# A change to a kernel

A Trainium2 kernel in Tile. Each change is traced through the code before it is run; then its result is given, and at the end why.

## The inputs

From the reference program:

~~~python
D_MODEL = 1024
BATCH = 1
SEQ = 2048
DEPTH = 1
N_META = 16
D_MIX = D_MODEL
GLA_HEADS = 4
GLA_DK = D_MIX // 4 // GLA_HEADS
GLA_DV = D_MIX // 2 // GLA_HEADS
GLA_RANK = 16
GLA_TAU = 16.0
GLA_CHUNK = 64
GLA_PAD = GLA_CHUNK - N_META
SWA_HEADS = 8
SWA_KV_HEADS = 2
SWA_GROUP = SWA_HEADS // SWA_KV_HEADS
SWA_HD = D_MIX // 2 // SWA_HEADS
SWA_WINDOW = 128
SWA_BLOCK = 128
ROPE_DIM = SWA_HD // 4
ROPE_THETA = 500000.0
D_FF = 4 * D_MODEL
EPS = 1e-5
IN_SIZES = (GLA_HEADS * GLA_DK,
            GLA_HEADS * GLA_DK,
            GLA_HEADS * GLA_DV,
            GLA_HEADS * GLA_DV,
            GLA_RANK,
            SWA_HEADS * SWA_HD,
            SWA_KV_HEADS * SWA_HD,
            SWA_KV_HEADS * SWA_HD)
D_IN = sum(IN_SIZES)
kernel_name = "hybrid_gla_swa_sink_meta_layer"
_drawn_inputs = setup_inputs
def setup_inputs(seed: int = 0) -> dict:
    key = jax.random.key(seed)
    ks = jax.random.split(key, 14)
    f32 = jnp.float32
    nrm = lambda k, shape, s: jax.random.normal(k, shape, f32) * s
    return {
        "x": nrm(ks[0], (BATCH, SEQ, D_MODEL), 1.0),
        "meta_tokens": nrm(ks[1], (N_META, D_MODEL), 1.0),
        "norm_mix_w": 1.0 + nrm(ks[2], (DEPTH, D_MODEL), 0.02),
        "w_in": nrm(ks[3], (DEPTH, D_MODEL, D_IN), D_MODEL ** -0.5),
        "w_gate_up": nrm(ks[4], (DEPTH, GLA_RANK, GLA_HEADS * GLA_DK), GLA_RANK ** -0.5),
        "b_gate": nrm(ks[5], (DEPTH, GLA_HEADS * GLA_DK), 0.1),
        "gla_norm_w": 1.0 + nrm(ks[6], (DEPTH, GLA_DV), 0.02),
        "sinks": nrm(ks[7], (DEPTH, SWA_HEADS), 1.0),
        "w_out": nrm(ks[8], (DEPTH, D_MIX, D_MODEL), D_MIX ** -0.5),
        "norm_ff_w": 1.0 + nrm(ks[9], (DEPTH, D_MODEL), 0.02),
        "w_ff1": nrm(ks[10], (DEPTH, D_MODEL, D_FF), D_MODEL ** -0.5),
        "w_ff2": nrm(ks[11], (DEPTH, D_FF, D_MODEL), D_FF ** -0.5),
        "final_norm_w": 1.0 + nrm(ks[12], (D_MODEL,), 0.02),
    }
def setup_inputs(seed=0):
    import zlib
    import numpy as np
    out = dict(_drawn_inputs(seed))
    spreads = {}
    factors = {'norm_mix_w': 3.112,
     'b_gate': 2.82,
     'gla_norm_w': 6.356,
     'sinks': 64.0,
     'norm_ff_w': 10.108,
     'final_norm_w': 8.265}
    for name, (base, spread) in spreads.items():
        noise = np.random.default_rng([zlib.crc32(name.encode()), seed]).standard_normal(out[name].shape)
        drawn = base * np.exp(spread * noise) if base else spread * noise
        out[name] = __import__('jax').numpy.asarray(drawn.astype(out[name].dtype))
    for name, factor in factors.items():
        out[name] = (out[name] * factor).astype(out[name].dtype)
    return out
~~~

## The kernel

This version passes the check below. Parts that the changes do not touch are left out, as marked.

~~~python
# ... lines 1 to 4 stand in the diff
from concourse import mybir
F32 = mybir.dt.float32
F32R = mybir.dt.float32r
U8 = mybir.dt.uint8
U32 = mybir.dt.uint32
AF = mybir.ActivationFunctionType
ALU = mybir.AluOpType
PSUM = bass.MemoryType.PSUM
DRAM = bass.MemoryType.DRAM
P = 128
D = 1024
L = 2048
KT = 8
NM = 16
NB = 512
TB = L // NB
# ... lines 21 to 24 left out
VH = 328
LEVELS = (64, 32, 16, 8, 4, 2, 1)
JOINT = 24
PLAIN = 32 - JOINT
GROUPS = [list(range(0, 8))] + ([list(range(8, PLAIN))] if PLAIN > 8 else [])
HALF_WAY = 3
# ... lines 31 to 36 stand in the diff
    def __init__(self, tc, a, out):
        self.tc, self.nc, self.a, self.out = tc, tc.nc, a, out
    def consts(self, cp):
# ... lines 40 to 42 left out
        self.nmix, self.nff, self.nfin = t[:, 0:8], t[:, 8:16], t[:, 16:24]
        self.sinks, self.hsel, self.gn, self.hmask = t[:, 24:32], t[:, 32:34], t[:, 34:35], t[:, 35:39]
        self.ones = cp.tile([P, P], F32, name="ones", tag="ones")
        nc.vector.memset(self.ones, 1.0)
# ... lines 47 to 50 left out
        ps = self.px.tile([P, NB], F32, name="warm", tag="sx")
        for _ in range(n):
# ... lines 53 to 74 left out
    def sumsq_add(self, src, acc, kt, n=NB, parts=P, fast=False):
        nc = self.nc
        if kt == 0:
            nc.scalar.activation(acc, src, AF.Square)
            return
        s = self.np_.tile([P, NB], F32, name="sq", tag="sq", bufs=3)[:parts, :n]
        nc.scalar.activation(s, src, AF.Square)
        (nc.vector if fast else nc.gpsimd).tensor_tensor(acc, acc, s, ALU.add)
    def rstd_bc(self, acc, n=NB, last=None):
        nc = self.nc
        ps = self.px.tile([P, NB], F32, name="psn", tag="sx")[:, :n]
        nc.tensor.matmul(ps, lhsT=self.ones, rhs=acc, start=True, stop=last is None)
        if last is not None:
            nc.tensor.matmul(ps, lhsT=self.ones, rhs=last, start=False, stop=True)
        return self.rsqrt_of(ps, n)
    def rsqrt_of(self, ps, n=NB):
        rb = self.np_.tile([P, NB], F32, name="rb", tag="rb", bufs=3)[:, :n]
        self.normed = self.rsqrt(self.np_, ps, n, 1.0 / D, rb), self.exped
        return rb
# ... lines 94 to 96 left out
        ps = self.px.tile([P, NB], F32, name="psn", tag="sx")[:n, :m]
        for j, acc in enumerate(accs):
            nc.tensor.matmul(ps[:, j : j + 1], lhsT=acc, rhs=self.ones[:, :1], start=True, stop=True)
        self.rsqrt(self.np_, ps, m, 1.0 / D, out, parts=n)
    def split_w(self, src, n=1024, key=None):
        nc, wp = self.nc, self.wp
        raw = wp.tile([P, 1024], F32, name="raw", tag="raw")[:, :n]
# ... lines 104 to 107 left out
        wh = wp.tile([P, 1024], F32R, name="wh", tag="wh")[:, :n]
        wl = wp.tile([P, 1024], F32R, name="wl", tag="wl")[:, :n]
# ... lines 110 to 112 left out
        if key not in self.low_at:
            nc.vector.tensor_tensor(wl, raw, wh.bitcast(F32), ALU.subtract)
            if key:
                at = self.low_at[key] = len(self.low_at)
                nc.sync.dma_start(out=self.lows[at, :, :n], in_=wl.bitcast(F32))
        return wh, wl
    def unit(self, name, dt=F32R, pool=None):
        pool = pool or self.ap_
        return pool.tile([P, 1024], dt, name=name, tag=pool.name)
# ... lines 122 to 124 left out
    def halves(self, name, dt, keep=None):
        rest = []
        def half():
            if not rest:
                t = self.unit(name, dt)
                if keep is not None:
                    keep.append(t)
                rest.extend((t[:, :NB], t[:, NB:]))
            return rest.pop(0)
        return half
# ... lines 135 to 139 left out
    def mm3(self, ps, wh, wl, ah, al, first, last, skip=False):
        nc = self.nc
        nc.tensor.matmul(ps, lhsT=wh, rhs=ah, start=first, stop=False, skip_group_check=skip)
        nc.tensor.matmul(ps, lhsT=wl, rhs=ah, start=False, stop=False, skip_group_check=skip)
        nc.tensor.matmul(ps, lhsT=wh, rhs=al, start=False, stop=last, skip_group_check=skip)
    def product(self, w, act, nk=KT, k0=0, n=NB, pool=None):
        wh, wl = w
        pool, tag = pool or (self.pd, "d")
        ps = pool.tile([P, NB], F32, name="psd", tag=tag)[:, :n]
# ... lines 149 to 193 left out
    def in_prep(self, blk, between=()):
        nc, a = self.nc, self.a
        acc = self.np_.tile([P, NB], F32, name="acc", tag="acc", bufs=2)
# ... lines 197 to 211 left out
        ps = self.pd.tile([P, NB], F32, name="psd", tag="d")[:, :48]
# ... lines 213 to 224 left out
        st = sp.tile([P, NB], F32, name="st", tag="st", bufs=3)
# ... lines 226 to 246 left out
            pt = self.px.tile([P, NB], F32, name="psn", tag="sx")
# ... lines 248 to 254 left out
        u, accs, rb, ws, xs = [[], []], [], [], [], {}
# ... lines 256 to 264 left out
            t = wp.tile([P, 768], F32, name="raw", tag="w0", bufs=4)
# ... lines 266 to 269 left out
            h = wp.tile([P, 768], F32R, name="wh", tag="h0", bufs=5)[:, :n]
            l = wp.tile([P, 768], F32R, name="wl", tag="l0", bufs=5)[:, :n]
# ... lines 272 to 283 left out
                accs.append(self.np_.tile([P, NB], F32, name="acc", tag="acc", bufs=2))
# ... lines 285 to 289 left out
        raw = {}
# ... lines 291 to 297 left out
        raw[1, 1] = load_w(2, 4)
# ... lines 299 to 303 left out
        raw[1] = raw[1, 1]
# ... lines 305 to 342 left out
    def in_proj(self, hf, sp, pools=None):
        nc, a = self.nc, self.a
        u, rb, accs, cs = [], [], [], []
# ... lines 346 to 390 left out
                    st = sp.tile([P, NB], F32, name="st", tag="st", bufs=3)[:, :VH]
# ... lines 392 to 396 left out
        first, last = range(F_Q, F_Q + 3), range(NFEAT - 3, NFEAT)
# ... lines 398 to 495 left out
        for _ in cover:
            pass
        later = [lambda f=f, v=v: f(v) for f in (rest(7, "12"), fourth, rest(5, "11")) for v in range(2)]
# ... lines 499 to 516 left out
        wh, wl = (self.wp.tile([P, 1024], F32R, name=n, tag=n)[:, : 2 * VH] for n in ("wh", "wl"))
# ... lines 518 to 586 left out
        def store(tok, ch, ps, other=None):
            st = sp.tile([P, NB], F32, name="st", tag="st", bufs=3)[:, :VH]
            if other is None:
                nc.scalar.activation(st, ps, AF.Copy, scale=rt[:, tok : tok + 1])
            else:
                STT(st, ps, rt[:, tok : tok + 1], other, ALU.mult, ALU.add)
            nc.sync.dma_start(out=self.vals[tok, :, ch * VH : (ch + 1) * VH], in_=st)
        order = [(p, i) for p in (1, 2, 6, 7, 4, 5, 3) for i in range(2)]
        at = 2
        def ahead(n):
            nonlocal at
            while at < min(n, len(order)):
                prepare(*order[at])
                at += 1
# ... lines 601 to 604 left out
        one, two, three = {}, {}, {}
# ... lines 606 to 663 left out
        wh = self.wp.tile([P, 1024], F32R, name="wh", tag="wh")
        wl = self.wp.tile([P, 1024], F32R, name="wl", tag="wl")
# ... lines 666 to 680 left out
        lo, up = slice(0, NB), slice(NB, 1024)
# ... lines 682 to 773 left out
        lo, up = slice(0, 64), slice(64, P)
# ... lines 775 to 780 left out
        h1 = kr[up, 2, cols].bitcast(F32)
# ... lines 782 to 792 left out
        blk, j = b // 4, b % 4
# ... lines 794 to 804 left out
        lo, up = slice(0, 64), slice(64, P)
# ... lines 806 to 828 left out
        for _ in range(START):
# ... lines 830 to 885 left out
        st = sp.tile([P, 8, 4], F32, name="sst", tag="sst", bufs=2)
# ... lines 887 to 895 left out
        hs = slice(4 * kv, 4 * kv + 4)
# ... lines 897 to 954 left out
        lo, up = slice(0, 64), slice(64, P)
# ... lines 956 to 986 left out
        ps = self.pd.tile([P, NB], F32, name="lr", tag="d")
# ... lines 988 to 995 left out
        ps = self.gpsum("z")
# ... lines 997 to 1004 left out
        at, n = 0, 512
# ... lines 1006 to 1025 left out
        ps = self.gpsum("kT")
# ... lines 1027 to 1033 left out
        ps = self.gpsum("kv")
# ... lines 1035 to 1049 left out
        wh = gp.tile([P, 256], F32R, name="wgh", tag="kT", bufs=1)
# ... lines 1051 to 1054 left out
        front, last = self.gla_front(gp, self.gla_gates(0, gp)), L // 256 - 1
# ... lines 1056 to 1071 left out
        for _ in gates:
# ... lines 1073 to 1099 left out
        for _ in outs:
# ... lines 1101 to 1115 left out
        for _ in gates:
# ... lines 1117 to 1125 left out
        ps = self.gpsum("lv")
# ... lines 1127 to 1172 left out
        ps = self.pd.tile([P, NB], F32, name="dg", tag="d")
# ... lines 1174 to 1223 left out
    def gla_out(self, b, gp, AT, qB, kT, v, eB):
# ... lines 1225 to 1232 left out
        st = gp.tile([P, 2, 4], F32, name="gst", tag="gst")
# ... lines 1234 to 1247 left out
        ps = self.outer(kT, v, P)
# ... lines 1249 to 1259 left out
        rf = r.rearrange("p a b -> p (a b)")
# ... lines 1261 to 1272 left out
    def load_mix(self, blks, mx, pool=None):
        nc = self.nc
        for i, blk in enumerate(blks):
# ... lines 1276 to 1278 left out
                t = self.wp.tile([P, 1024], F32, name="mx", tag="raw")
# ... lines 1280 to 1288 left out
    def start_mix(self, blks, pool=None):
        mx = []
        return self.load_mix(blks, mx, pool), mx
    def out_proj(self, blk, mx, halloc, acc, after=None, ws=()):
        nc, a = self.nc, self.a
        hs = []
        for m in range(KT):
            w = ws[m] if m < len(ws) else self.split_w(a["wo"][m].rearrange("p k c -> p (k c)"), key=("wo", m))
            h = halloc()
            nc.sync.dma_start(out=h, in_=a["x"][blk, :, m, :])
            ps = yield from self.product(w, lambda k: mx[k])
            nc.vector.tensor_tensor(h, h, ps, ALU.add)
            self.sumsq_add(h, acc, m, fast=True)
            hs.append(h)
            if after:
                after(m, h)
            yield
        return hs
    def acc_tile(self):
        return self.np_.tile([P, NB], F32, name="acc", tag="acc", bufs=2)
    def trunk(self, blk, ahead_of, hid_unit, last):
        nc, a = self.nc, self.a
        ahead, mx = self.ahead or self.start_mix([blk])
        for _ in ahead:
            pass
        self.ahead = None
        acc = self.acc_tile()
        units = []
        def keep(m, h):
            nc.sync.dma_start(out=self.hmid[blk, :, m, :], in_=h)
        hs = yield from self.out_proj(blk, mx[0], self.halves("h", F32, units), acc, keep)
        f = []
        for m in range(KT):
            f.append(self.pair("f"))
# ... lines 1323 to 1336 stand in the diff
                self.rms.append(rb[0])
            r = self.np_.tile([P, NB], F32, name="fr", tag="sq", bufs=3)
            nc.vector.scalar_tensor_tensor(r, ps, 0.0, rb[0], ALU.max, ALU.mult)
            nc.scalar.activation(r, r, AF.Square)
            t = hid_unit(ff)
            h, l = t[:, :NB], t[:, NB:]
            nc.scalar.activation(h, r, AF.Copy)
            nc.vector.tensor_tensor(l, r, h.bitcast(F32), ALU.subtract)
            if last and ff in groups[0]:
                nc.sync.dma_start(out=self.held[ff], in_=t.bitcast(F32))
# ... lines 1347 to 1359 stand in the diff
            for m in range(KT):
                w = self.split_w(lambda t: self.w2_load(t, group, m), len(group) * P, ("w2", g, m))
                ps = yield from self.product(w, lambda k: hid[group[k]], len(group))
                nc.vector.tensor_tensor(hs[m], hs[m], ps, ALU.add)
                if g == len(groups) - 1:
                    if m % 2:
                        nc.sync.dma_start(out=self.hpart[blk, :, m - 1 : m + 1, :], in_=two(units[m // 2]))
                    if not last and m >= 2:
# ... lines 1368 to 1375 stand in the diff
        for g, group in enumerate(groups):
            until = group[-1] + 2 if g < len(groups) - 1 else group[-1] + 1
            while done < until:
                yield from up(done)
# ... lines 1380 to 1402 stand in the diff
        wl = self.wp.tile([P, 1024], F32R, name="wl", tag="wl")
        nc.scalar.activation(wh, src, AF.Copy)
        return (wh, wl), lambda: nc.vector.tensor_tensor(wl, src, wh.bitcast(F32), ALU.subtract)
    def w2_load(self, t, group, m):
        at = 0
        while at < len(group):
            k = group[at] % 8
            n = min(8 - k, len(group) - at)
            src = self.a["w2"][group[at] // 8, m, :, k : k + n, :].rearrange("p k c -> p (k c)")
# ... lines 1412 to 1429 stand in the diff
            self.nc.sync.dma_start(out=u.bitcast(F32), in_=self.held[len(hid)])
            hid.append((u[:, :NB], u[:, NB:]))
    def normed_tile(self, t, u, rb):
        for k in range(2):
            h = t[:, k * NB : (k + 1) * NB]
            m = 2 * u + k
            self.nc.vector.scalar_tensor_tensor(h, h, self.nff[:, m : m + 1], rb, ALU.mult, ALU.mult)
    def stage(self, blks, ax, hb, pq, spots):
        nc = self.nc
        ops = {n: [] for n in range(1, 8)}
        hu = [[], []]
        st = dict(blks=blks, ax=ax, hb=hb, pq=pq, ops=ops, hu=hu, rb=[])
        def op_hi(n, src):
            h, l = self.unit("oh", F32R, spots[n].pop(0)), self.unit("ol", F32R, spots[n].pop(0))
            nc.scalar.activation(h, src, AF.Copy)
            for c in (slice(0, NB), slice(NB, 1024)):
                ops[n].append((h[:, c], l[:, c]))
            return lambda: nc.vector.tensor_tensor(l, src, h.bitcast(F32), ALU.subtract)
        def normed(j, u):
            self.normed_tile(hu[j][u], u, st["rb"][j])
# ... lines 1450 to 1509 stand in the diff
            self.w2_load(raw, GROUPS[0], m)
        else:
            self.nc.sync.dma_start(out=raw, in_=self.a["wo"][m].rearrange("p k c -> p (k c)"))
    def cov_low(self, st, m):
        wl = st.setdefault("cov_wl", {})[m] = self.wp.tile([P, 1024], F32R, name="wl", tag="wl")
        if m > 1:
            at = self.low_at[("w2", 0, m) if st["tail"] else ("wo", m)]
            self.nc.sync.dma_start(out=wl.bitcast(F32), in_=self.lows[at])
        return wl
    def cov_split(self, st, m):
        nc = self.nc
        wh = self.wp.tile([P, 1024], F32R, name="wh", tag="wh")
        wl = st.get("cov_wl", {}).pop(m, None) or self.cov_low(st, m)
        st["cov_wl"].pop(m, None)
        raw = st["cov_raw"].pop(m)
        nc.scalar.activation(wh, raw, AF.Copy)
# ... lines 1526 to 1572 stand in the diff
        nc, a = self.nc, self.a
        tail, blks, ax, hb, pq = (st[n] for n in ("tail", "blks", "ax", "hb", "pq"))
        hu, rb, ops, op_hi, normed = (st[n] for n in ("hu", "rb", "ops", "op_hi", "normed"))
# ... lines 1576 to 1581 stand in the diff
        def raw_tile(name):
            return self.wp.tile([P, 1024], F32, name=name, tag="raw")
        def w_load(j, i):
# ... lines 1585 to 1588 left out
        def hi_a(j):
            w, W[j]["lo_a"] = w_hi(W[j]["r0"])
# ... lines 1591 to 1612 left out
        lows = {}
        def hi(n, u, src):
            lows[n, u] = op_hi(n, src)
        b11, b21, b12, b22 = hu[0][:2], hu[0][2:], hu[1][:2], hu[1][2:]
        t1 = [None, None]
# ... lines 1618 to 1620 left out
        def sum_2(u):
            TT(b11[u], b22[u], t1[u], ALU.subtract)
            hi(6, u, b11[u])
        def sum_3(u):
            TT(b12[u], b22[u], b12[u], ALU.subtract)
        def sum_4(u):
            TT(b21[u], b21[u], b11[u], ALU.subtract)
        add_up = lambda: (sums(0), sum_d(0))
        now = 0
        chain = [
            (1.23, 0, lambda: sum_1(0)),
            (1.23, 0, lambda: sum_2(0)),
            (1.23, 0, lambda: sum_1(1)),
            (1.23, 0, lambda: sum_2(1)),
            (1.23, 6, lambda: lows[6, 0]()),
            (1.23, 6, lambda: lows[6, 1]()),
            (0, 0, lambda: hi(5, 0, t1[0])),
            (1.23, 0, lambda: sum_3(0)),
            (1.23, 5, lambda: lows[5, 0]()),
            (0, 0, lambda: hi(5, 1, t1[1])),
            (1.23, 0, lambda: sum_3(1)),
            (1.23, 5, lambda: lows[5, 1]()),
            (1.23, 0, lambda: sum_4(0)),
            (1.23, 0, lambda: sum_4(1)),
            (0, 0, lambda: hi_a(0), 10),
            (1.23, 1, lambda: W[0]["lo_a"]()),
            (2.8, 0, add_up, 12),
            (0, 0, lambda: hi_b(0)),
            (1.23, 6, lambda: W[0]["lo_b"]()),
            (0, 0, lambda: hi(7, 0, b12[0]), 16),
            (0, 0, lambda: hi(7, 1, b12[1])),
            (0, 0, lambda: hi_c(0)),
            (1.23, 7, lambda: lows[7, 0]()),
            (1.23, 5, lambda: W[0]["lo_c"]()),
            (1.23, 7, lambda: lows[7, 1]()),
            (0, 0, lambda: hi_d(0), 17),
            (0, 0, lambda: hi(4, 0, b21[0])),
            (0.69, 8, lambda: W[0]["lo_d"]()),
            (0, 0, lambda: hi(4, 1, b21[1]), 18),
            (1.23, 4, lambda: lows[4, 0]()),
            (1.23, 4, lambda: lows[4, 1]()),
            (0, 0, lambda: hi(3, 0, b22[0]), 19),
            (0, 0, lambda: hi(3, 1, b22[1])),
# ... lines 1664 to 1677 stand in the diff
            budget += us
            while chain and budget >= chain[0][0] and (len(chain[0]) < 4 or now >= chain[0][3]):
                cost, _, fn = chain.pop(0)[:3]
                budget -= cost
                fn()
# ... lines 1683 to 1698 stand in the diff
            if i % 2 == 0:
                if i // 2 + 1 < 8:
                    self.cov_split(st, i // 2 + 1)
                if i // 2 + 2 < 8 and i // 2 + 2 not in st["cov_raw"]:
# ... lines 1703 to 1752 stand in the diff
                c = slice(k * P, (k + 1) * P)
                self.mm3(ps, wh[:, c], wl[:, c], h, l, first and k == 0, k == 3, True)
# ... lines 1755 to 1757 left out
        def bank(i):
            pool, tag = ((self.pd, "d"), (pq, "q"))[i]
# ... lines 1760 to 1775 left out
        def close_2(o):
            TT(o["u2"], o["c11"], o["t5"], ALU.add)
            o["t4"], _ = self.pair("t4", F32)
            TT(o["t4"], o["s"], o["u2"], ALU.subtract)
        if tail:
            W2 = Second(self, ax, hb, pq, ((0, 1, 2, 3), (4, 5, 6)), 0, 0, hops, (self.hres[0], self.hres[1]))
            W2.add_last()
# ... lines 1783 to 1790 stand in the diff
            mids = old is not None and old["j"] < full
            for slot, (n, b) in enumerate(((1, "b0"), (6, "b1"), (2, "b0"), (5, "b2"), (7, "b1"), (4, "b3"), (3, "b2"))):
                if n in (5, 4):
                    o[b] = bank(n == 4)
                todo = plan[min(j, 1)][slot] if nxt else ""
# ... lines 1796 to 1798 left out
                if mids and slot == 2:
                    to_ops(old, ((0, "c00"), (1, "s"), (2, "c11")))
                if mids and slot == 3:
# ... lines 1802 to 1855 left out
                if slot == 5:
# ... lines 1857 to 1859 left out
                if "c" in todo:
                    hi_c(j + 1)
# ... lines 1862 to 1869 stand in the diff
        close_0(old)
        W2.prepare_lo(1)
        while later:
            later.pop(0)()
        if not tail:
            to_ops(old, ((1, "s"), (2, "c11")))
            W2.job(0, lambda: (close_1(old), to_ops(old, ((4, "t5"), (6, "t3")))), front=True)
# ... lines 1877 to 1886 stand in the diff
    def last_down(self, blks, hs, units, hid, ws, rest, pq):
        nc = self.nc
        pools = ((self.pd, "d"), (pq, "q"))
        def final(nb, c, acc, sq=None):
            n = c.stop - c.start
            rf = self.rstd_bc(acc[:, c], n, sq)
            yield
            for m in (0, 1, 4, 5):
                h = units[nb][m % 2][m // 4].rearrange("p (two c) -> p two c", two=2)[:, :, c]
                o = self.unit("o", F32).rearrange("p (k c) -> p k c", k=1024 // n)[:, :2, :]
                nc.vector.tensor_tensor(o, h, rf.unsqueeze(1).to_broadcast([P, 2, n]), ALU.mult)
# ... lines 1898 to 1900 left out
        for nb, c in [(0, slice(0, NB)), (1, slice(0, 256)), (1, slice(256, NB))]:
            n = c.stop - c.start
            tail = nb == 1 and c.stop == NB
# ... lines 1904 to 1939 left out
        for _ in todo:
            pass
    def drive(self, dense, until=lambda: False):
        for _ in dense:
            self.mix_stage()
            if until():
                return
    def mix_stage(self):
        for s in list(self.streams):
            if next(s, self) is self:
# ... lines 1950 to 1953 left out
    def run(self):
        tc, nc = self.tc, self.nc
        nc.scalar.preload_act_table_set("natural_log_exp_and_others")
# ... lines 1957 to 1963 stand in the diff
        self.half_way = False
        with (
            tc.tile_pool(name="scratch", bufs=1, space=DRAM) as dr,
            tc.tile_pool(name="const", bufs=1) as cp,
            tc.tile_pool(name="norm", bufs=1) as self.np_,
            tc.tile_pool(name="wts", bufs=3) as self.wp,
            tc.tile_pool(name="acts", bufs=16) as self.ap_,
            contextlib.ExitStack() as rest,
            tc.tile_pool(name="pd", bufs=3, space=PSUM) as self.pd,
            tc.tile_pool(name="px", bufs=2, space=PSUM) as self.px,
        ):
            self.feat = dr.tile([TB, P, NFEAT, NB], F32, name="feat", tag="feat")
            self.vals = dr.tile([L // P, P, VC], F32, name="vals", tag="vals")
            self.mix = dr.tile([TB, P, KT, NB], F32, name="mix", tag="mix")
            self.hres = dr.tile([2, P, KT, NB], F32, name="hres", tag="hres")
            self.hops = dr.tile([7, 7, P, 2, NB], F32, name="hops", tag="hops")
            self.hops_j = dr.tile([JOINT // 4, 7, P, 2, NB], F32, name="hops_j", tag="hops_j")
            self.hmid = dr.tile([2, P, KT, NB], F32, name="hmid", tag="hmid")
            self.hpart = dr.tile([2, P, KT, NB], F32, name="hpart", tag="hpart")
# ... lines 1983 to 1989 stand in the diff
            sa = left.enter_context(tc.tile_pool(name="sa", bufs=1, side="right"))
            metas = contextlib.ExitStack()
            self.mp = metas.enter_context(tc.tile_pool(name="mp", bufs=1, side="right"))
            with (
                tc.tile_pool(name="w0", bufs=1) as w0,
                tc.tile_pool(name="pe", bufs=3, space=PSUM) as pe,
# ... lines 1996 to 1998 left out
            with (
                tc.tile_pool(name="tw", bufs=16) as self.tw,
                tc.tile_pool(name="vw", bufs=1) as self.vw,
                tc.tile_pool(name="pe", bufs=3, space=PSUM) as self.pe,
# ... lines 2003 to 2006 left out
            with (
                tc.tile_pool(name="pm", bufs=1, space=PSUM) as self.pm,
                tc.tile_pool(name="mixc", bufs=1) as mc,
                tc.tile_pool(name="swa", bufs=1) as sp,
                tc.tile_pool(name="gla", bufs=1) as gp,
            ):
# ... lines 2013 to 2023 left out
                hb = self.hb = rest.enter_context(tc.tile_pool(name="hb", bufs=5, side="right"))
                hid_unit = lambda ff: self.unit("hid", F32R, hb if ff % 9 < 5 else self.ap_)
                self.drive(self.trunk(0, lambda: self.start_mix([1]), hid_unit, False))
                last = self.trunk(1, None, lambda ff: self.unit("hid", F32R), True)
                self.drive(last, lambda: self.half_way)
                self.need_mix(16)
            with (
                tc.tile_pool(name="ax", bufs=16) as ax,
                tc.tile_pool(name="pq", bufs=3, space=PSUM) as pq,
            ):
# ... lines 2034 to 2040 stand in the diff
        (0, 0, False, "c21", ALU.add),
        (3, 3, False, "c21", ALU.add),
# ... lines 2043 to 2048 left out
    def __init__(self, lay, ax, hb, pq, groups, flip, k0, hops, srcs):
        self.lay, self.nc, self.a, self.ax, self.hb, self.pq = lay, lay.nc, lay.a, ax, hb, pq
        self.w_hi, self.k0, self.hops, self.srcs = lay.w_hi, k0 // 2, hops, srcs
# ... lines 2052 to 2054 left out
        for pairs in groups:
# ... lines 2056 to 2067 left out
        self.R, self.B, self.w, self.b, self.acc, self.low = {}, {}, {}, {}, {}, {}
# ... lines 2069 to 2083 left out
        for s in range(2, len(self.steps)):
            self.job(s - self.AHEAD, self.prepare, s)
        for u in range(2):
            self.job(3 * n, self.sum_acc, "f", "e", "f", u)
            self.job(3 * n + 1, self.sum_acc, "e", "e", "x", u)
        self.hid, self.ws, self.raw = [None] * 4, [None] * 8, {}
    def add_last(self):
        for k, at in enumerate((34, 36, 39, 40)):
            self.job(at - 4, self.load_hid, k)
            self.job(at, self.split_hid, k)
# ... lines 2094 to 2117 stand in the diff
    def load_r(self, kp, quad):
        t = self.R[kp, quad] = self.lay.unit("rw", F32, self.ax)
        k = 2 * (self.k0 + kp)
        src = self.a["w2q"][k : k + 2, :, quad * NB : (quad + 1) * NB]
        self.nc.sync.dma_start(out=two(t), in_=src.rearrange("k p c -> p k c"))
    def load_b(self, s):
        st = self.steps[s]
        t = self.B[s] = self.lay.unit("b", F32)
        self.nc.sync.dma_start(out=two(t), in_=self.hops[st["kp"], st["op"]])
    def load_acc(self, name, j, odd, pool=None):
        self.acc[name] = []
# ... lines 2129 to 2146 left out
        self.hid[k] = self.split(self.raw["h", k])
# ... lines 2148 to 2158 left out
    def sum_4(self, kp):
        self.combine(kp, 1, 1, 0, ALU.subtract)
# ... lines 2161 to 2163 left out
        st = self.steps[s]
# ... lines 2165 to 2176 left out
    def before(self, slot):
        if slot % 2 == 0:
            self.do(slot // 2)
        if slot == -4:
            self.prepare_hi(0)
        elif slot == -2:
            self.prepare_lo(0)
            self.prepare_hi(1)
    def do(self, at):
        for fn in self.jobs.pop(at, ()):
            fn()
    def run(self):
        lay, nc = self.lay, self.nc
        pools = ((lay.pd, "d"), (self.pq, "q"))
# ... lines 2191 to 2196 left out
        for s, st in enumerate(self.steps):
# ... lines 2198 to 2212 left out
        acc = self.acc
        tiles = {n: [acc[n][m // 2][:, (m % 2) * NB : (m % 2 + 1) * NB] for m in range(4)] for n in ("c11", "c21", "e", "f")}
        hs = [[None] * KT for _ in range(2)]
# ... lines 2216 to 2218 left out
        rest = [lambda: evict(*read)]
# ... lines 2220 to 2274 left out
    hs = np.zeros((P, 2), np.float32)
# ... lines 2276 to 2293 left out
~~~

## The check

Each version is built for the chip and then run in the instruction-level simulator with its race detector on. The run must end, and the outputs must be finite and agree with the reference within bounds. A version can fail by a data race, a semaphore race, a deadlock, NaN or inf, wrong values, a read of memory that it has not written, or a refusal by the build. The simulator fills memory that was never written with NaN and refuses most reads of bytes that still belong to an earlier tile. Tile gives a tile its slot at its first write; tiles of one tag take their slots in the order in which the code first writes them, while other ready work may be reordered; a deadlock over slots is found when the kernel is built.

## Change 1, to the kernel above

~~~diff
--- before.py
+++ after.py
@@ -1,4 +1,5 @@
 import contextlib
+import itertools
 import numpy as np
 import concourse.bass as bass
 import concourse.tile as tile
@@ -31,6 +32,8 @@
 F_SK, F_SQ, F_Q, F_K, F_R = 0, 1, 5, 7, 9
 NFEAT = 13
 START, PACE = 9, 9
+HU = ((12, 9), (10, 7), (7, 4), (5, 2))
+HELD = ((3, (1, 1, 0)), (2, (1, 1, 0)), (1, (1, 0)))[:]
 def two(t):
     return t.rearrange("p (k c) -> p k c", k=2)
 class Layer:
@@ -1323,14 +1326,14 @@
             self.split_scaled(hs[m], self.nff[:, m : m + 1], f[m])
         rb = []
         hid = {}
-        early = self.early_steps = self.early()
+        early = self.early() if last else None
         ws = []
         def weights(ff):
             return self.split_w(a["w1"][ff].rearrange("p k c -> p (k c)"), key=("w1", ff))
         def up(ff):
             w = ws.pop() if ws else weights(ff)
             ps = yield from self.product(w, lambda k: f[k])
-            if last and HALF_WAY - 2 < ff < PLAIN - 1:
+            if last and 0 < ff < PLAIN - 1:
                 ws.append(weights(ff + 1))
             if not rb:
                 rb.append(self.rstd_bc(acc))
@@ -1347,13 +1350,8 @@
             else:
                 hid[ff] = h, l
             if last:
-                self.half_way = ff >= HALF_WAY
-                if ff <= HALF_WAY:
+                for _ in range(8 // PLAIN):
                     next(early, None)
-                    next(early, None)
-                else:
-                    for _ in range(3):
-                        next(self.prefetch, None)
             yield
         def down(g):
             group = groups[g]
@@ -1368,8 +1366,6 @@
                         self.ahead = self.ahead or ahead_of()
                         for _ in range(2 if len(group) < 8 else 3):
                             next(self.ahead[0], None)
-                if last:
-                    next(self.prefetch, None)
                 yield
         groups = GROUPS
         done = 0
@@ -1380,23 +1376,10 @@
                 done += 1
             if g or not last:
                 yield from down(g)
-    def outputs(self, blk, tiles):
-        nc = self.nc
-        acc = self.acc_tile()
-        for m in range(KT):
-            self.sumsq_add(tiles[m], acc, m, fast=True)
-            if m % 2:
-                yield
-        rf = self.rstd_bc(acc)
-        yield
-        for m in range(KT + 1):
-            if m < KT:
-                h = tiles[m]
-                nc.vector.scalar_tensor_tensor(h, h, self.nfin[:, m : m + 1], rf, ALU.mult, ALU.mult)
-            if m:
-                nc.sync.dma_start(out=self.out[blk, :, m - 1, :], in_=tiles[m - 1])
-            if m % 2 == 0:
-                yield
+        if last:
+            for _ in early:
+                pass
+            yield from self.third()
     def w_hi(self, src):
         nc = self.nc
         wh = self.wp.tile([P, 1024], F32R, name="wh", tag="wh")
@@ -1412,18 +1395,33 @@
             self.nc.sync.dma_start(out=t[:, at * P : (at + n) * P], in_=src)
             at += n
     def early(self):
-        nc = self.nc
-        self.hu0, (self.mix2, self.mx2) = [], self.start_mix([2], lambda k: self.hb if k < 5 else self.ap_)
-        for u in range(4):
-            t = self.unit("hu", F32)
-            nc.sync.dma_start(out=two(t), in_=self.hmid[0, :, 2 * u : 2 * u + 2, :])
-            self.hu0.append(t)
-        yield
-        for u in range(6):
-            next(self.mix2)
-            if u < 4:
-                self.normed_tile(self.hu0[u], u, self.rms[0])
-            yield
+        mix, self.mx2 = self.start_mix([2], lambda k: self.hb if k < 5 else self.ap_)
+        yield from mix
+    def third(self):
+        nc = self.nc
+        self.hu = [[], []]
+        def before():
+            for blk in range(2):
+                for u in range(4):
+                    t = self.unit("hu", F32)
+                    nc.sync.dma_start(out=two(t), in_=self.hmid[blk, :, 2 * u : 2 * u + 2, :])
+                    self.hu[blk].append(t)
+                yield
+            for blk in range(2):
+                for u in range(4):
+                    self.normed_tile(self.hu[blk][u], u, self.rms[blk])
+                    if u % 2:
+                        yield
+        self.prefetch = before()
+        units = []
+        def after(m, h):
+            if m % 2:
+                nc.sync.dma_start(out=self.hres[0, :, m - 1 : m + 1, :], in_=two(units[m // 2]))
+            self.half_way = m >= HALF_WAY
+            for _ in range(2):
+                next(self.prefetch, None)
+        self.acc2 = self.acc_tile()
+        yield from self.out_proj(2, self.mx2[0], self.halves("h", F32, units), self.acc2, after)
     def held_units(self, hid, pools):
         for pool in pools:
             u = self.unit("hid", F32R, pool)
@@ -1450,60 +1448,34 @@
         st.update(op_hi=op_hi, normed=normed)
         return st
     def joint_pair(self, blks, ax, hb, pq):
-        nc, a = self.nc, self.a
-        spots = {1: [ax] * 4, 2: [ax] * 4, 6: [ax] * 4, 5: [None] * 4, 7: [hb] * 4, 4: [hb, ax, None, None], 3: [ax] + [None] * 3}
+        spots = {
+            1: [hb] * 4, 2: [ax] * 4, 6: [ax] * 4, 5: [None] * 4, 7: [ax] * 4,
+            4: [hb, ax, None, None], 3: [ax] + [None] * 3,
+        }
         st = self.stage(blks, ax, hb, pq, spots)
         st.update(tail=False, rb=self.rms, t1=[None, None])
-        for _ in self.early_steps:
-            pass
-        st["mx"], mix = self.mx2, self.mix2
-        hu = st["hu"]
-        hu[0] += self.hu0
-        self.hu0 = None
-        def load():
-            for u in range(4):
-                t = self.unit("hu", F32, ax)
-                nc.gpsimd.dma_start(out=two(t), in_=self.hmid[blks[1], :, 2 * u : 2 * u + 2, :])
-                hu[1].append(t)
-        def norm(u):
-            st["normed"](1, u)
-            st["normed"](1, u + 1)
-        def op(n, u):
-            st["op_hi"](n, hu[0][u])()
-            st["op_hi"](n, hu[0][u + 1])()
-        def prefetch():
-            load()
-            for _ in range(3):
-                next(mix, None)
-                yield
-            op(1, 0)
-            next(mix, None)
-            yield
-            norm(0)
-            yield
-            norm(2)
-            yield
-            op(2, 2)
-            yield
-            for _ in mix:
-                yield
-        self.prefetch = prefetch()
+        for j in range(2):
+            st["hu"][j] += self.hu[j]
+        self.hu = None
+        mix, st["mx"] = self.start_mix([3], ax)
+        self.prefetch = itertools.chain(self.prefetch, mix)
         return st
     def joint_run(self, st):
-        nc = self.nc
         for _ in self.prefetch:
             pass
         for m in range(3):
             self.cov_load(st, m)
         self.cov_split(st, 0)
-        st["hid"], st["units"], st["acc"] = st["mx"][0], [], self.acc_tile()
-        for u in range(4):
-            t = self.unit("h", F32)
-            nc.sync.dma_start(out=two(t), in_=self.a["x"][2, :, 2 * u : 2 * u + 2, :])
-            st["units"].append(t)
-        st["hs"] = [st["units"][m // 2][:, (m % 2) * NB : (m % 2 + 1) * NB] for m in range(KT)]
+        st["hid"], st["units"], st["acc"], st["hs"] = st["mx"][0], [], self.acc_tile(), []
+        for u in range(2):
+            self.cov_unit(st, u)
         with self.tc.manual_schedule():
             self.ordered(st)
+    def cov_unit(self, st, u):
+        t = self.unit("h", F32)
+        self.nc.sync.dma_start(out=two(t), in_=self.a["x"][3, :, 2 * u : 2 * u + 2, :])
+        st["units"].append(t)
+        st["hs"] += [t[:, :NB], t[:, NB:]]
     def cov_load(self, st, m):
         raw = st.setdefault("cov_raw", {})[m] = self.wp.tile([P, 1024], F32, name="raw", tag="raw")
         if st["tail"]:
@@ -1526,47 +1498,16 @@
         if m < 2:
             nc.vector.tensor_tensor(wl, raw, wh.bitcast(F32), ALU.subtract)
         st.setdefault("cov_w", {})[m] = wh, wl
-    def tail_pair(self, blks, ax, hb, pq):
-        nc, a = self.nc, self.a
-        spots = {1: [ax] * 4, 2: [ax] * 4, 6: [ax] * 4, 5: [ax] * 3 + [None], 7: [hb] * 4, 4: [hb] + [None] * 3, 3: [None] * 4}
+    def tail_stage(self, blks, ax, hb, pq):
+        spots = {
+            1: [hb] * 4, 2: [ax] * 3 + [None], 6: [None] * 4, 5: [ax, ax, None, None], 7: [ax] * 4,
+            4: [ax] * 4, 3: [hb, ax, ax, None],
+        }
         st = self.stage(blks, ax, hb, pq, spots)
-        st.update(tail=True, t1=[ax, ax], hs=self.left[0], rb=[self.rb2], hid=[])
-        ahead, mx = self.ahead
-        self.ahead = None
-        acc = st["acc"] = self.acc_tile()
-        hu, normed, op_hi = st["hu"], st["normed"], st["op_hi"]
-        for u in range(4):
-            t = self.unit("hu", F32)
-            nc.sync.dma_start(out=two(t), in_=self.hres[0, :, 2 * u : 2 * u + 2, :])
-            hu[0].append(t)
-        done = []
-        def store(m, h):
-            nc.sync.dma_start(out=self.hres[1, :, m, :], in_=h)
-        def after(m, h):
-            done.append((m, h))
-            if m:
-                store(*done[m - 1])
-            for _ in range((2, 2, 0, 2, 1, 1, 1, 1)[m]):
-                next(self.finish, None)
-            if m in (4, 5):
-                normed(0, 2 * m - 8)
-                normed(0, 2 * m - 7)
-            if m in (6, 7):
-                op_hi(m - 5, hu[0][2 * m - 12])()
-                op_hi(m - 5, hu[0][2 * m - 11])()
-            if m == 3:
-                self.held_units(st["hid"], [hb] * 5)
-            if m == 7:
-                self.cov_load(st, 0)
-                self.cov_load(st, 1)
-                self.held_units(st["hid"], [None] * 3)
-                store(m, h)
-        for _ in ahead:
-            pass
-        yield from self.out_proj(blks[1], mx[0], self.halves("h", F32, hu[1]), acc, after, self.left[1])
-        for _ in self.finish:
-            pass
-        self.cov_split(st, 0)
+        st.update(tail=True, t1=[None, None], hid=[])
+        return st
+    def tail_pair(self, st):
+        st["hs"] = self.left[0]
         with self.tc.manual_schedule():
             self.ordered(st)
     def ordered(self, st):
@@ -1576,6 +1517,8 @@
         hs1, hid3, w_hi = st["hs"], st["hid"], self.w_hi
         nj, j0, full = (16, 0, 14) if tail else (JOINT // 2, PLAIN // 2, JOINT // 2)
         hops = self.hops if tail else self.hops_j
+        nk = len(GROUPS[0]) if tail else KT
+        rest = self.rest if tail else []
         lo_half, up_half = slice(0, NB), slice(NB, 1024)
         TT = nc.vector.tensor_tensor
         W = {}
@@ -1664,14 +1607,16 @@
             (1.23, 3, lambda: lows[3, 0]()),
             (1.23, 3, lambda: lows[3, 1]()),
         ]
-        if tail:
-            chain[:0] = [
-                (3.0, 0, lambda: rb.append(self.rsqrt_of(psn))),
-                (1.38, 0, lambda: normed(1, 0)),
-                (1.38, 0, lambda: normed(1, 1)),
-                (1.38, 0, lambda: normed(1, 2)),
-                (1.38, 0, lambda: normed(1, 3)),
-            ]
+        chain[:0] = [
+            (0, 0, lambda: hi(1, 0, b11[0])),
+            (0, 0, lambda: hi(1, 1, b11[1])),
+            (1.23, 1, lambda: lows[1, 0]()),
+            (0, 0, lambda: hi(2, 0, b21[0])),
+            (1.23, 1, lambda: lows[1, 1]()),
+            (0, 0, lambda: hi(2, 1, b21[1])),
+            (1.23, 2, lambda: lows[2, 0]()),
+            (1.23, 2, lambda: lows[2, 1]()),
+        ]
         budget = 0.0
         def work(us):
             nonlocal budget
@@ -1683,16 +1628,16 @@
         def need(n):
             while any(c[1] == n for c in chain):
                 work(max(chain[0][0] - budget, 0))
-        psn, adds = None, None
+        adds = None
         def cov_add(m, ps):
             TT(hs1[m], hs1[m], ps, ALU.add)
             if tail:
-                nc.sync.dma_start(out=self.hone[m // 2, :, m % 2, :], in_=hs1[m])
+                nc.sync.dma_start(out=self.hone[1, m // 2, :, m % 2, :], in_=hs1[m])
                 return
             if 0 < m < KT - 1:
                 self.sumsq_add(hs1[m - 1], st["acc"], m - 1, fast=True)
             if m % 2:
-                nc.sync.dma_start(out=self.hres[0, :, m - 1 : m + 1, :], in_=two(st["units"][m // 2]))
+                nc.sync.dma_start(out=self.hres[1, :, m - 1 : m + 1, :], in_=two(st["units"][m // 2]))
         for i in range(16):
             m, half = i // 2, i % 2
             now = i
@@ -1703,50 +1648,54 @@
                     self.cov_load(st, i // 2 + 2)
             if i in (6, 11):
                 w_load(0, int(i == 11))
+            if not tail and i in (3, 7):
+                self.cov_unit(st, (i + 1) // 4 + 1)
             if half == 0:
                 ps = self.pd.tile([P, NB], F32, name="psd", tag="d")
             wh, wl = st["cov_w"][m]
-            for k in range(4 * half, 4 * half + 4):
+            for k in range(nk // 2 * half, nk // 2 * (half + 1)):
                 c = slice(k * P, (k + 1) * P)
-                self.mm3(ps, wh[:, c], wl[:, c], *hid3[k], k == 0, k == 7)
-            if i == 1 and tail:
-                psn = self.px.tile([P, NB], F32, name="psn", tag="sx")
-                nc.tensor.matmul(psn, lhsT=self.ones, rhs=st["acc"], start=True, stop=True)
+                self.mm3(ps, wh[:, c], wl[:, c], *hid3[k], k == 0, k == nk - 1)
             if adds:
                 cov_add(*adds)
             adds = (m, ps) if half else None
             if i >= (2 if tail else 0):
                 work(2.72 - ((0.69 if tail else 1.38) if half == 0 else 0))
+            if tail and i < 2:
+                for _ in range(6):
+                    if rest:
+                        rest.pop(0)()
         cov_add(*adds)
         now = 16
         if not tail:
             budget = 0.0
-        f_acc, f_state = None, {}
-        def f_load(u):
-            t = f_state[u] = self.unit("h1", F32)
-            nc.sync.dma_start(out=two(t), in_=self.hone[u])
-        def f_square(u, i):
-            nonlocal f_acc
-            if f_acc is None:
-                f_acc = self.acc_tile()
-            self.sumsq_add(f_state[u][:, i * NB : (i + 1) * NB], f_acc, 2 * u + i, fast=True)
-        def f_norm():
-            f_state["rf"] = self.rstd_bc(f_acc)
-        def f_scale(u, i):
-            h = f_state[u][:, i * NB : (i + 1) * NB]
+        f_acc, f_state = [None, None], {}
+        def f_load(b, u):
+            t = f_state[b, u] = self.unit("h1", F32)
+            nc.sync.dma_start(out=two(t), in_=self.hone[b, u])
+        def f_square(b, u, i):
+            if f_acc[b] is None:
+                f_acc[b] = self.acc_tile()
+            self.sumsq_add(f_state[b, u][:, i * NB : (i + 1) * NB], f_acc[b], 2 * u + i, fast=True)
+        def f_norm(b):
+            f_state["rf", b] = self.rstd_bc(f_acc[b])
+        def f_scale(b, u, i):
+            h = f_state[b, u][:, i * NB : (i + 1) * NB]
             m = 2 * u + i
-            nc.vector.scalar_tensor_tensor(h, h, self.nfin[:, m : m + 1], f_state["rf"], ALU.mult, ALU.mult)
+            nc.vector.scalar_tensor_tensor(h, h, self.nfin[:, m : m + 1], f_state["rf", b], ALU.mult, ALU.mult)
             if i:
-                nc.sync.dma_start(out=self.out[1, :, m - 1 : m + 1, :], in_=two(f_state[u]))
+                nc.sync.dma_start(out=self.out[b, :, m - 1 : m + 1, :], in_=two(f_state[b, u]))
         later = []
         if not tail:
-            later.append(lambda: setattr(self, "rb2", self.rstd_bc(st["acc"])))
-        for of in (f_square, f_scale) if tail else ():
-            for u in range(4):
-                later += [lambda u=u: f_load(u), lambda: None, lambda: None]
-                later += [lambda u=u, i=i, of=of: of(u, i) for i in range(2)]
-            if of is f_square:
-                later += [lambda: None, f_norm]
+            later.append(lambda: st2["rb"].append(self.rstd_bc(self.acc2)))
+            later.append(lambda: st2["rb"].append(self.rstd_bc(st["acc"])))
+        for b in range(2) if tail else ():
+            for of in (f_square, f_scale):
+                for u in range(4):
+                    later += [lambda b=b, u=u: f_load(b, u), lambda: None, lambda: None]
+                    later += [lambda b=b, u=u, i=i, of=of: of(b, u, i) for i in range(2)]
+                if of is f_square:
+                    later += [lambda: None, lambda b=b: f_norm(b)]
         def pair_product(ps, w, n, first):
             wh, wl = w
             for k, (h, l) in enumerate(ops[n]):
@@ -1783,8 +1732,10 @@
         else:
             pairs = tuple(range(nj // 2))
             part = self.hpart[0], self.hmid[1]
-            W2 = Second(self, ax, hb, pq, (pairs[:3], pairs[3:]), 1, PLAIN // 2, hops, (part[0], part[1]))
-            W2.add_mix(st)
+            n = 3 + len(pairs) % 2
+            W2 = Second(self, ax, hb, pq, (pairs[:n], pairs[n:]), 1, PLAIN // 2, hops, (part[0], part[1]))
+            st2 = self.tail_st = self.tail_stage([2, 3], ax, hb, pq)
+            W2.add_tail(st2)
         for j in range(nj):
             o = {"j": j, "b0": bank(0), "b1": bank(1)}
             nxt = j < nj - 1
@@ -1862,8 +1813,10 @@
                     sum_d(j + 1)
                 if slot == 6:
                     relu2(o["s"])
-                if j >= 2 and slot in (3, 6, 0) and later:
-                    later.pop(0)()
+                if j >= 2 and slot in (3, 6, 0):
+                    for _ in range(2):
+                        if later:
+                            later.pop(0)()
                 if j >= nj - 2:
                     W2.before(7 * (j - nj) + slot)
             old = o
@@ -1877,10 +1830,11 @@
             W2.job(1, lambda: (close_2(old), to_ops(old, ((5, "u2"), (3, "t4")))), front=True)
         hs, units, hid, ws, rest = W2.run()
         if not tail:
-            for fn in rest:
-                fn()
-            self.finish = self.outputs(blks[0], hs[0])
-            self.left = hs[1], W2.wo
+            self.rest = rest
+            rest.pop(0)()
+            for m in range(KT):
+                rest.append(lambda m=m: nc.sync.dma_start(out=self.hone[0, m // 2, :, m % 2, :], in_=hs[0][m]))
+            self.left = (hs[1],)
             return
         for _ in self.last_down(blks, hs, units, hid, ws, rest, pq):
             pass
@@ -1957,7 +1911,6 @@
         self.have_v = self.have_s = self.have_r = 0
         self.done_s = self.done_g = 0
         self.ahead = None
-        self.finish = None
         self.left = None
         self.rms = []
         self.low_at = {}
@@ -1983,7 +1936,7 @@
             self.lows = dr.tile([4 + KT + PLAIN + KT * len(GROUPS), P, 1024], F32, name="lows", tag="lows")
             self.held = dr.tile([8, P, 1024], F32, name="held", tag="held")
             self.hlast = dr.tile([4, P, 2, NB], F32, name="hlast", tag="hlast")
-            self.hone = dr.tile([4, P, 2, NB], F32, name="hone", tag="hone")
+            self.hone = dr.tile([2, 4, P, 2, NB], F32, name="hone", tag="hone")
             self.consts(cp)
             self.warm_up()
             left = contextlib.ExitStack()
@@ -2034,7 +1987,7 @@
                 st = self.joint_pair([0, 1], ax, hb, pq)
                 self.drive(last)
                 self.joint_run(st)
-                self.drive(self.tail_pair([2, 3], ax, hb, pq))
+                self.tail_pair(self.tail_st)
 class Second:
     AHEAD = 2
     ORDER = (
@@ -2094,24 +2047,23 @@
         for mp, at in enumerate((42, 44, 45, 47)):
             self.job(at - 5, self.load_w, mp)
             self.job(at, self.split_ws, mp)
-    def add_mix(self, st):
+    def add_tail(self, st):
         lay, end = self.lay, len(self.steps)
-        lay.ahead = lay.start_mix([3], self.ax)
-        self.wo = []
-        def ahead():
-            next(lay.ahead[0], None)
-        for i in range(4):
-            self.job(end - 10 + 2 * i, ahead)
-            self.job(end - 8 + 2 * i, ahead)
-        def wo_load():
-            self.raw["wo"] = lay.wp.tile([P, 1024], F32, name="raw", tag="raw")
-            self.nc.sync.dma_start(out=self.raw["wo"], in_=self.a["wo"][0].rearrange("p k c -> p (k c)"))
-        def wo_split():
-            w, lo = lay.w_hi(self.raw["wo"])
-            lo()
-            self.wo.append(w)
-        self.job(end - 6, wo_load)
-        self.job(end - 1, wo_split)
+        def load(j, u):
+            t = lay.unit("hu", F32, self.ax)
+            self.nc.sync.dma_start(out=two(t), in_=lay.hres[j, :, 2 * u : 2 * u + 2, :])
+            st["hu"][j].append(t)
+        def norm(j, u):
+            st["normed"](j, u)
+        for i, (at, then) in enumerate(HU):
+            for u in range(2):
+                self.job(end - at, load, i // 2, 2 * (i % 2) + u)
+                self.job(end - then + u, norm, i // 2, 2 * (i % 2) + u)
+        for at, pools in HELD:
+            self.job(end - at, lay.held_units, st["hid"], [self.ax if p else None for p in pools])
+        self.job(end - 3, lay.cov_load, st, 0)
+        self.job(end - 2, lay.cov_load, st, 1)
+        self.job(end - 1, lay.cov_split, st, 0)
     def job(self, at, fn, *args, front=False):
         jobs = self.jobs.setdefault(at, [])
         jobs.insert(0 if front else len(jobs), lambda: fn(*args))
~~~

### Trace

1. Hunks in order.
 - Import of `itertools`, and the constants `HU` and `HELD`.
 - `trunk`: `early` exists only for the last block, and `third()` is run after it.
 - `outputs` is removed. `early` is rewritten to load mix block 2.
 - `third` is new: it loads and norms eight `hu` units (ap_) and stores `hres[0]`.
 - `joint_pair`: new `spots`, with mix 3 loaded into ax.
 - `joint_run` and `cov_unit`: `h` units are loaded in steps.
 - `tail_stage`/`tail_pair`: new spots, no out-projection.
 - `ordered`: `nk`, `rest`, the new chain head, `hone[2, ...]`, and `later` at two per pop.
 - `Second.add_mix` becomes `add_tail`: `hu` loads into ax, norms, `held_units` and `cov_load`.

2. Constants: `JOINT = 24`, so `PLAIN = 8` and `GROUPS` is one list of eight. `8 // PLAIN` is 1. In the joint stage `nj = 12`, there are six pairs, and `n = 3 + 6 % 2 = 3`, the same split as before.

3. Does `joint_pair` copy `self.hu` before it is filled? `half_way` turns true at m = 3. `before()` yields 2 + 4 = 6 times and `after` advances it twice per m, so it is exhausted at m = 3, ahead of the yield that lets `drive` return. Both lists hold four units and `self.hu = None` harms nothing. Closed.

4. Who writes `hres` before the tail reads it? `third` stores `hres[0, :, m-1:m+1]` for odd m, and the joint `cov_add` stores `hres[1, ...]` for odd m. `add_tail` loads both inside the later `W2.run()`. The `rb` entries are appended by two lambdas in `later`, which the loop pops at j = 2, before `W2.run()`. Closed.

5. Does 12 pops of `rest` (six at i = 0, six at i = 1) cover it? Eight hone stores are appended, so four earlier entries fit. The lines that build `rest` inside `run` are left out, so the count cannot be verified.

6. Slots in the joint stage, ap_ (16). At i = 7 there are hu 8, t1 2, op 5 u0 2, and h units 1, 2, 3, which is 15. (Unit 0 ends with `cov_add(2)` at i = 6.) `lows[5, 0]` then ends t1[0], leaving 14, and `hi(5, 1, t1[1])` takes two, which makes 16. ax holds mix 8 + op 2 4 + op 6 4 = 16. hb holds op 1 with 4 of 5. Op 7 (ax) is gated at `now >= 16`, after the mix units' last read. It fits exactly.

7. To test this way of counting, the old tail is counted too. ax: ops 1, 2, 6 give 12, t1 gives 2 and `hi(5, 0)` gives 2, which is 16; then t1[0] ends and the third ax unit of op 5 takes its place. ap_: hu 8, held 3, hs at most 4 and one of op 5 is at most 16. hb: held 5. It fits, so the model of live units agrees with the passing code.

8. Slots in the new tail, ax (16, one tag, since `unit` uses `tag=pool.name`).
 - `add_tail` loads `lay.unit("hu", F32, self.ax)` for four (j, half) entries times two u: 8 units.
 - `HELD = ((3, (1, 1, 0)), (2, (1, 1, 0)), (1, (1, 0)))` with `self.ax if p else None` gives 2 + 2 + 1 = 5 in ax and 3 in ap_.
 - The chain head runs `hi(2, 0, ...)` and `hi(2, 1, ...)`, popping from `2: [ax] * 3 + [None]`: 3 in ax. Running total 16.
 - `hi(1, ...)` takes hb and `hi(6, ...)` takes ap_, so neither adds to ax.
 - `hi(5, 0, t1[0])` pops `5: [ax, ax, None, None]`: two more, total 18.

9. Is anything in ax released before `hi(5, 0)`?
 - hu: `b11` is rewritten by `sum_2` and read by `sum_4`; `b21` is written by `sum_4` and read by `hi(4, ...)`; `b12` goes through `sum_3` and is read by `hi(7, ...)` at gate 16; `b22` is read by `hi(3, ...)` at gate 19. `sum_4`, and the hi 7, 4 and 3 entries, all come later in the chain than `hi(5, 0)`, so all 8 stay live.
 - op 2: its tiles sit in `ops[2]` for `pair_product`, after the cov loop. Live.
 - held: `hid3[k]` is read for every m, k 0..3 at even i and 4..7 at odd i, so the last reads are at i = 14 and 15. All 5 live.
 None is released.

10. When is `hi(5, 0)` issued? The tail works from i = 2, with 2.03 at even i and 2.72 at odd i. Cumulative: 2.03, 4.75, 6.78, 9.50, 11.53, 14.25 at i = 7. Costs ahead of it are 4 × 1.23 (ops 1 and 2), 4 × 1.23 (sums) and 2 × 1.23 (lows 6) = 12.30. So it comes at i = 7, with gate absent (three-element entry). The budget at i = 7 suffices, and the position lies before i = 15.

11. What does it wait for? The ScalarE copy into op 5's first ax unit needs a slot freed by held units, whose last reads are TensorE matmuls at i = 14 and 15. Those need `cov_w[7]`, from `cov_split(st, 7)` at i = 12, whose `nc.scalar.activation(wh, raw, AF.Copy)` stands later on the same ScalarE queue. The Trainium skill states under "PSUM — Partial Sum Buffer" that ScalarE's queue is strict FIFO. The stage runs inside `manual_schedule()`, so the written order stands. The copy waits on matmuls that wait on a later copy: a cycle.

12. Could the ap_ side offer relief? At that point it holds held 3, op 2 1, op 6 4, t1 2 and at most 3 hs units: 13. It has free slots, but each tile is bound to the pool its spot names, so ax stays over by two. With all pools together the live set would fit, so the fault lies in the distribution.

13. Remaining places: cov tiles in `wts` (raw 0 and 1, then one split at end - 1) follow the pattern of the old `wo` split. `hone[b, u]` is indexed consistently, and `f_acc` needs two `acc` slots at most. No earlier failure shows.

14. Weighing: the slot cycle in ax follows from the printed counts on any schedule, and is found when the kernel is built, before any data runs. The unseen length of `rest` is only a possible second matter. The forecast is a deadlock over the ax slots in the tail stage at `hi(5, 0)`.

Verdict before the run: it deadlocks (chance of passing: 7 in 100).

### Result

The version deadlocked.

~~~text
DeadlockException: Deadlock detected!
Tile oh_13450 (needed by I-13452, InstActivation from kernel.py::1442) is waiting for a slot of tag 'ax' of pool 'ax' (bufs=16); all of that tag's slots are held by hid_13193, hid_13195, hid_13227, hid_13229, hid_13261, hu_12838, hu_12840, hu_12912, hu_12914, hu_13035, hu_13037, hu_13117, hu_13119, oh_13347, oh_13363, ol_13348.
Tile raw_13498 (needed by I-13499, InstDMACopy from kernel.py::1395) is waiting for a slot of tag 'raw' (without tag= or offset=, a tile's tag is its name) of pool 'wts' (bufs=3); all of that tag's slots are held by r_13415, raw_13413, raw_13458.
If the tiles on a line above must be live at the same time, raise bufs= for their tag or give some of them another tag.
  line 2240, in kernel: with tile.TileContext(nc) as tc:
~~~

## Trying a fix

Steps 8 to 11 found it: `oh_13450` is `hi(5, 0)`, and eight `hu`, five `hid` and three op 2 tiles hold the 16 ax slots; `raw_13498` waits behind it. In this fix op 5 leaves ax. Op 3 takes its place: its copies come after the held units' last reads.

~~~diff
--- before.py
+++ after.py
@@ -1501,6 +1501,6 @@
     def tail_stage(self, blks, ax, hb, pq):
         spots = {
-            1: [hb] * 4, 2: [ax] * 3 + [None], 6: [None] * 4, 5: [ax, ax, None, None], 7: [ax] * 4,
-            4: [ax] * 4, 3: [hb, ax, ax, None],
+            1: [hb] * 4, 2: [ax] * 3 + [None], 6: [None] * 4, 5: [hb, None, None, None], 7: [ax] * 4,
+            4: [ax] * 4, 3: [ax] * 4,
         }
         st = self.stage(blks, ax, hb, pq, spots)
~~~

The totals stay hb 5, ax 15, ap_ 8. Early ax is 8 + 5 + 3 = 16, and ap_ stays at 15 or less. At op 3, ax holds 11 op and two `hu` tiles; two highs and a low make 16, where the old spots made 17. The main risk is the last `Second`: ax now holds more operands that are released late, and its left-out loads may need those slots sooner. Chance of passing: 66 in 100.

The patched version passed the check.

The run confirms that the two `spots` lines clear the deadlock in the check; the patched version was not run on a chip. They cure the fault by placement alone, with the written order, `HELD` and the pool totals unchanged. The patch gives up op 5's `ax` places and leaves more late-released operands there. The 17 at op 3 is a count that no run showed, and the limit of 15 in ap_ and the risk in `Second` rest partly on left-out lines.

## Why change 1 failed

When all slots of its tag are held, a new tile waits until a tile of that tag is released, and, where `manual_schedule()` keeps the written order, that release must not depend on anything written behind the waiting copy in a strict FIFO queue. The message gives the slot rule, and the code gives the written order.

Before the change, by the trace's count, the tail kept its `hu` units in ap_ and its held units outside ax. There `hi(5, 0)` still found two places, and the end of `t1[0]` made room for the next.

On a chip. The build stops while the instructions are being ordered, so no program exists and nothing reaches a chip.

The trace in hindsight. Steps 8 to 11 decided it and hold. Step 11 did not mention the `raw` tiles of the second line, which follow likely from the same blocked copy.

Step 5 rested on left-out lines, the contents of `rest`. The patched version keeps that code and passed, so it is no fault in the check. Step 7's old count used hs 4, whose source lines are partly left out. Step 13 looked only for earlier failures and did not count ax at op 3. Step 14 says that the cycle follows on any schedule, which is too wide: it needs the written order that step 11 names, because with `hi(5, 0)` issued after the held units' last reads those slots would come free.

To carry over. When operands are moved between fixed-size tile pools, add up the live tiles of each tag at every new first write. Where the slots are full, check that the expected release does not depend on an instruction that must come after that write.
